# A change to a kernel

A Trainium2 kernel in raw Bass. Each change is traced through the code before it is run; then its result is given, and at the end why.

## The inputs

From the reference program:

~~~python
D_MODEL = 2048
BATCH = 1
SEQ = 256
DEPTH = 1
HEAD_DIM = 128
MIX_WIDTH = D_MODEL
N_HEADS = MIX_WIDTH // HEAD_DIM
N_HEADS_MOBA = N_HEADS // 2
N_HEADS_DIL = N_HEADS - N_HEADS_MOBA
W_MOBA = N_HEADS_MOBA * HEAD_DIM
W_DIL = N_HEADS_DIL * HEAD_DIM
QKV_SPLITS = (W_MOBA, 2 * W_MOBA, 3 * W_MOBA, 3 * W_MOBA + W_DIL, 3 * W_MOBA + 2 * W_DIL)
ROT_DIM = HEAD_DIM // 4
ROPE_THETA = 500000.0
MOBA_BLOCK = 256
MOBA_TOPK = 3
MOBA_QCHUNK = 32
DIL_PAIRS = ((128, 1), (512, 4), (2048, 16))
DIL_BLOCK = 128
D_FF = 4 * D_MODEL
CONV_WIDTH = 3
RMS_EPS = 1e-6
SCALE = HEAD_DIM ** -0.5
NEG = -1e30
kernel_name = 'hymba_moba_dilated_convffn_block'
_drawn_inputs = setup_inputs
def setup_inputs(seed: int = 0) -> dict:
    key = jax.random.key(seed)
    ks = jax.random.split(key, 14)
    f32 = jnp.float32
    def nrm(k, shape, scale):
        return jax.random.normal(k, shape, f32) * scale
    def gain(k, n):
        return 1.0 + 0.02 * jax.random.normal(k, (DEPTH, n), f32)
    return {
        'x': jax.random.normal(ks[0], (BATCH, SEQ, D_MODEL), f32),
        'positions': jnp.broadcast_to(jnp.arange(SEQ, dtype=jnp.int32), (BATCH, SEQ)),
        'attn_pre_g': gain(ks[1], D_MODEL),
        'w_qkv': nrm(ks[2], (DEPTH, D_MODEL, 3 * MIX_WIDTH), D_MODEL ** -0.5),
        'moba_out_g': gain(ks[3], W_MOBA),
        'dil_out_g': gain(ks[4], W_DIL),
        'w_o': nrm(ks[5], (DEPTH, MIX_WIDTH, D_MODEL), MIX_WIDTH ** -0.5),
        'attn_post_g': gain(ks[6], D_MODEL),
        'ffn_pre_g': gain(ks[7], D_MODEL),
        'w_gate': nrm(ks[8], (DEPTH, D_MODEL, D_FF), D_MODEL ** -0.5),
        'w_up': nrm(ks[9], (DEPTH, D_MODEL, D_FF), D_MODEL ** -0.5),
        'conv_w': nrm(ks[10], (DEPTH, CONV_WIDTH, D_FF), CONV_WIDTH ** -0.5),
        'conv_b': nrm(ks[11], (DEPTH, D_FF), 0.01),
        'w_down': nrm(ks[12], (DEPTH, D_FF, D_MODEL), D_FF ** -0.5),
        'ffn_post_g': gain(ks[13], D_MODEL),
    }
def setup_inputs(seed=0):
    import zlib
    import numpy as np
    out = dict(_drawn_inputs(seed))
    spreads = {}
    factors = {'moba_out_g': 17.632,
     'dil_out_g': 16.813,
     'attn_post_g': 3.406,
     'ffn_pre_g': 3.417,
     'conv_b': 24.02,
     'ffn_post_g': 16.659}
    for name, (base, spread) in spreads.items():
        noise = np.random.default_rng([zlib.crc32(name.encode()), seed]).standard_normal(out[name].shape)
        drawn = base * np.exp(spread * noise) if base else spread * noise
        out[name] = __import__('jax').numpy.asarray(drawn.astype(out[name].dtype))
    for name, factor in factors.items():
        out[name] = (out[name] * factor).astype(out[name].dtype)
    return out
~~~

## The kernel

This version passes the check below. Parts that the changes do not touch are left out, as marked.

~~~python
from contextlib import ExitStack
import concourse.bass as bass
from concourse import mybir
ALU = mybir.AluOpType
ACT = mybir.ActivationFunctionType
AX_X = mybir.AxisListType.X
F32 = mybir.dt.float32
F32R = mybir.dt.float32r
I32 = mybir.dt.int32
P = 128
SEQ = 256
D = 2048
DFF = 4 * D
DH = 128
# ... lines 15 to 17 left out
TT = SEQ // P
KT = D // P
FT = DFF // P
CHUNK = 512
# ... lines 22 to 24 left out
UNIT = 1024
RING = 4
CHUNK_UNITS = KT // 2
QUAD_UNITS = 3 * CHUNK_UNITS
OUT_CHUNKS = D // CHUNK
O_START = QUADS * QUAD_UNITS
O_UNITS = OUT_CHUNKS * CHUNK_UNITS
F_START = O_START + O_UNITS
F_ITERS = DFF // CHUNK
F_UNITS = 2 * CHUNK_UNITS
D_START = F_START + F_ITERS * F_UNITS
D_UNITS = 8
D_ITERS = FT // 4
KEYS = 3 * P
SCALE = float(DH) ** -0.5
EPS = 1e-6
ROT = DH // 4
# ... lines 42 to 48 left out
class Chain:
    def __init__(self, eng, sem):
        self.eng, self.sem, self.base, self.n = eng, sem, 0, 0
    def link(self, ins):
        ins.then_inc(self.sem, 1)
        self.n += 1
    def settle(self):
        self.eng.wait_ge(self.sem, self.base + self.n)
# ... lines 57 to 65 left out
def layer_kernel(nc, x, positions, attn_pre_g, w_qkv, moba_dil_g, w_o, attn_post_g, ffn_pre_g,
                 w_gate, w_up, conv, w_down, ffn_post_g, identity, score_mask, key_count,
                 rope_cols, out):
    with ExitStack() as ctx:
        def sb(name, shape, dt=F32):
            return ctx.enter_context(nc.sbuf_tensor(name, shape, dt))
        def sem(name):
            return ctx.enter_context(nc.semaphore(name))
# ... lines 74 to 77 left out
        w_hi = [sb(f"w_hi{s}", [P, UNIT], F32R) for s in range(RING)]
        w_lo = [sb(f"w_lo{s}", [P, UNIT], F32R) for s in range(RING)]
        ident = sb("ident", [P, P])
        ones = sb("ones", [P, P])
        diag = sb("diag", [P, TT, P])
        post_g = sb("post_g", [P, D])
        ffn_g = sb("ffn_g", [P, D])
        cols = sb("cols", [P, 3 * KT])
        conv_c = sb("conv_c", [P, 4, FT])
        rope_c = sb("rope_c", [ROT, 2])
        wait_carrier = sb("wait_carrier", [ROT, 1])
        rope_cos = sb("rope_cos", [ROT, SEQ])
        rope_sin = sb("rope_sin", [ROT, SEQ])
        rms_bc = sb("rms_bc", [P, SEQ])
        group_bc = sb("group_bc", [P, SEQ])
        minus_half = sb("minus_half", [P, TT])
        sumsq = sb("sumsq", [P, TT])
        var = sb("var", [P, TT])
        rms_row = sb("rms_row", [P, TT])
        y_sumsq = sb("y_sumsq", [P, TT, OUT_CHUNKS])
# ... lines 98 to 104 left out
        def place(name, shape, dt=F32, at=None):
            if at is not None:
                plan["at"] = at
            size = 4
            for n in shape[1:]:
                size *= n
            t = nc.alloc_sbuf_tensor_at(name, shape, dt, offset=arena_at + plan["at"])
            plan["at"] += size
            assert plan["at"] <= ARENA, (name, plan["at"])
            return t
# ... lines 115 to 126 left out
        mask_t = place("mask_t", [P, 2, KEYS])
        count_t = place("count_t", [P, 2, KEYS])
# ... lines 129 to 132 left out
        y_gain = place("y_gain", [P, TT, D], at=48 * KIB)
        aT = place("aT", [P, FT, SEQ], at=0)
        gates = [place(f"gate{s}", [P, SEQ]) for s in range(2)]
        conv_acc = [place(f"conv_acc{s}", [P, SEQ]) for s in range(2)]
        act_g = place("act_g", [P, CT, SEQ])
        a_hi = [place(f"a_hi{s}", [P, 2, SEQ], F32R) for s in range(2)]
        a_lo = [place(f"a_lo{s}", [P, 2, SEQ], F32R) for s in range(2)]
        trash = place("trash", [P, TT, D], at=0)
        y_out = place("y_out", [P, TT, D], at=0)
        angle = place("angle", [ROT, SEQ], at=48 * KIB)
# ... lines 143 to 153 stand in the diff
        s_stage = [sem(f"stage_full{s}") for s in range(RING)]
        s_hi = sem("w_hi_ready")
        s_lo = sem("w_lo_ready")
        s_used = sem("unit_used")
# ... lines 158 to 162 left out
        s_var = sem("var_ready")
        s_rms = sem("rms_ready")
# ... lines 165 to 169 left out
        s_angle = sem("angles_ready")
        s_sin = sem("sines_ready")
        s_table = sem("rope_tables_ready")
# ... lines 173 to 190 left out
        s_y_sq = sem("y_squared")
        s_y_out = sem("y_evacuated")
        s_gate_out = sem("gate_evacuated")
        s_conv = sem("conv_ready")
        s_gelu = sem("gelu_ready")
        s_gelu_rms = sem("gelu_scaled")
# ... lines 197 to 202 stand in the diff
        s_store = sem("result_stored")
        s_dve = sem("dve_steps")
        s_pool = sem("pool_steps")
# ... lines 206 to 208 left out
        o_last = {c: max(m for m, (cc, _) in enumerate(o_units) if cc == c) for c in range(OUT_CHUNKS)}
# ... lines 210 to 212 left out
        TAIL_END = TAIL_UNITS + RING - 1
# ... lines 214 to 225 left out
        DOWN_DONE = D_START + D_ITERS * D_UNITS
        x_rows = x.rearrange("(t p) d -> p t d", p=P)
        out_rows = out.rearrange("(t p) d -> p t d", p=P)
# ... lines 229 to 235 left out
        def _(sp):
            def load(rnd, s, src, parts):
                wait_from(sp, s_lo, 4 * rnd + s - 3)
                dst = stage[s][:, :].rearrange("p (a n) -> p a n", a=parts)
                sp.dma_start(dst, src).then_inc(s_stage[s], 16)
            for h in range(2):
                for t in range(TT):
                    sp.dma_start(resid[:, t, h * (D // 2):(h + 1) * (D // 2)],
                                 x_rows[:, t, h * (D // 2):(h + 1) * (D // 2)]).then_inc(s_x[h], 16)
            def load_quad(i):
                for part in range(3):
                    col = (i // CHUNKS_PER_GROUP) * (3 * GROUP_W) + part * GROUP_W \
                        + (i % CHUNKS_PER_GROUP) * CHUNK
                    for kp in range(CHUNK_UNITS):
# ... lines 250 to 256 stand in the diff
            for m, (c, kp) in enumerate(o_units):
                load((O_START + m) // RING, m % RING,
                     o_rows[:, 2 * kp:2 * kp + 2, c * CHUNK:(c + 1) * CHUNK], 2)
            with sp.Fori(0, F_ITERS) as i:
                for n in range(F_UNITS):
                    rows = gate_rows if n < CHUNK_UNITS else up_rows
                    kp = n % CHUNK_UNITS
                    load(i * (F_UNITS // RING) + F_START // RING + n // RING, n % RING,
                         rows[:, 2 * kp:2 * kp + 2, bass.ds(i * CHUNK, CHUNK)], 2)
            with sp.Fori(0, D_ITERS) as i:
# ... lines 267 to 275 stand in the diff
        @block.scalar
# ... lines 277 to 291 stand in the diff
                nc.scalar.copy(w_hi[s][:, :], stage[s][:, :]).then_inc(s_hi, 1)
            def residual_high(b, done, gain):
                act.wait_ge(s_xT, done + b + 1)
                for kk in range(2):
                    k = 2 * b + kk
                    nc.scalar.activation(hT_hi[:, k, :], bank[4 + b % 4][:, kk * SEQ:(kk + 1) * SEQ],
                                         ACT.Copy, scale=cols[:, gain + k:gain + k + 1]).then_inc(s_hT_hi, 1)
            def residual_sumsq():
                for t in range(TT):
                    nc.scalar.activation(trash[:, t, :], resid[:, t, :], ACT.Square,
                                         accum_out=sumsq[:, t:t + 1]).then_inc(s_sumsq, 1)
            def attend(i, n, at):
                for h in range(CT):
# ... lines 305 to 310 left out
                    if n == at[h] + 6:
                        act.wait_ge(s_pT, g + 1)
                        nc.scalar.copy(pT[:, :], bank[O_BANK][:, 0:KEYS]).then_inc(s_pT_out, 1)
                    if n == at[h] + 7:
                        act.wait_ge(s_pv, g + 1)
                        nc.scalar.copy(oT[:, bass.ds(g, 1), :],
                                       bank[O_BANK][:, 0:SEQ]).then_inc(s_o_out, 1)
                        nc.scalar.activation(o_sq[:, :], bank[O_BANK][:, 0:SEQ],
                                             ACT.Square).then_inc(s_o_out, 1)
            def v_rows(i):
                act.wait_ge(s_used, v_done(i))
                for t in range(TT):
                    nc.scalar.activation(V[:, t, :], bank[V_BANK + t][:, :], ACT.Copy,
                                         scale=rms_row[:, t:t + 1]).then_inc(s_v_out, 1)
            def mix_high(half):
# ... lines 326 to 344 stand in the diff
                    attend(i, n, ATTEND_AT)
# ... lines 346 to 351 stand in the diff
            def y_squares(c, t, b, signal):
                wait_from(act, signal, c * TT + t)
                nc.scalar.activation(chunk_trash[:, :], bank[b][:, :], ACT.Square,
                                     accum_out=y_sumsq[:, t, c:c + 1]).then_inc(signal, 1)
            for m in range(O_UNITS):
                high_part((O_START + m) // RING, m % RING)
# ... lines 358 to 364 left out
                for c in range(OUT_CHUNKS - 1):
                    if m == min(o_last[c] + 4, O_UNITS - 1):
                        act.wait_ge(s_used, y_done(c))
                        for t in range(TT):
                            y_squares(c, t, 2 * c + t, s_y_sq)
# ... lines 370 to 376 stand in the diff
                y_squares(c, t, 2 * c + t, s_y_sq)
            def ffn_gelu(i, n):
                j = n - 12
                if not 0 <= j < CT:
                    return
                wait_from(act, s_up_out, i * CT)
                act.wait_ge(s_conv, i * CT + j + 1)
                nc.scalar.activation(act_g[:, j, :], conv_acc[j % 2][:, :],
                                     ACT.Gelu_apprx_tanh).then_inc(s_gelu, 1)
# ... lines 386 to 391 stand in the diff
                if n >= RING:
                    high_part((F_START + n) // RING, n % RING)
                ffn_gelu(0, n)
            with act.Fori(1, F_ITERS) as i:
                for n in range(F_UNITS):
                    high_part(i * (F_UNITS // RING) + F_START // RING + n // RING, n % RING)
                    ffn_gelu(i, n)
            def down(i):
                for n in range(D_UNITS):
                    if n % 4 == 0:
                        kk = n // 4
                        wait_from(act, s_used, i * D_UNITS + (D_START + n - 4)
                                  if not (isinstance(i, int) and i == 0) else 0)
                        if isinstance(i, int) and i == 0:
                            act.wait_ge(s_up_out, 4)
                        nc.scalar.copy(a_hi[kk][:, :, :],
                                       aT[:, bass.ds(i * 4 + 2 * kk, 2), :]).then_inc(s_a_hi, 1)
                    high_part(i * (D_UNITS // RING) + D_START // RING + n // RING, n % RING)
            down(0)
# ... lines 411 to 420 stand in the diff
            nc.gpsimd.memset(ones[:, :], 1.0).then_inc(s_ones, 1)
            nc.gpsimd.memset(minus_half[:, :], -0.5).then_inc(s_half, 1)
            pool.wait_ge(s_half, 1)
            def inverse_root(k, dst=rms_row):
                pool.wait_ge(s_var, k + 1)
                nc.gpsimd.tensor_tensor(dst[:, :], var[:, :], minus_half[:, :], ALU.pow).then_inc(s_rms, 1)
            inverse_root(0)
            pool.wait_ge(s_table, 1)
            def rotate(idx, t, h):
# ... lines 430 to 434 left out
                nc.gpsimd.tensor_tensor(t[0:ROT, h, :], t[0:ROT, h, :], sh[:, :], ALU.add).then_inc(s_rope, 1)
# ... lines 436 to 444 left out
            inverse_root(1, group_row)
            rotate_quad(QUADS - 1)
            inverse_root(2, group_row)
            inverse_root(3)
            inverse_root(4)
            def scale_gelu(i, j):
                pool.wait_ge(s_gelu, i * CT + j + 1)
                nc.gpsimd.tensor_tensor(act_g[:, j, :], act_g[:, j, :], rms_bc[:, :],
                                        ALU.mult).then_inc(s_gelu_rms, 1)
            pool.wait_ge(s_bc_copied, 4)
# ... lines 455 to 461 stand in the diff
            def low_part(rnd, s):
                dve.wait_ge(s_hi, 4 * rnd + s + 1)
                wait_from(dve, s_used, 4 * rnd + s - 3)
                nc.vector.tensor_tensor(w_lo[s][:, :], stage[s][:, :], w_hi[s][:, :].bitcast(F32),
                                        ALU.subtract).then_inc(s_lo, 1)
            def residual_low(b, done, gain):
                dve.wait_ge(s_hT_hi, done + 2 * b + 2)
                for kk in range(2):
                    k = 2 * b + kk
                    nc.vector.scalar_tensor_tensor(
                        out=hT_lo[:, k, :], in0=bank[4 + b % 4][:, kk * SEQ:(kk + 1) * SEQ],
                        scalar=cols[:, gain + k:gain + k + 1], in1=hT_hi[:, k, :].bitcast(F32),
                        op0=ALU.mult, op1=ALU.subtract).then_inc(s_hT_lo, 1)
            def mean_square(width):
                nc.vector.tensor_scalar(var[:, :], sumsq[:, :], 1.0 / width, EPS,
                                        ALU.mult, ALU.add).then_inc(s_var, 1)
            def diagonals(k, factor=rms_row):
                dve.wait_ge(s_rms, k + 1)
                for t in range(TT):
                    nc.vector.tensor_scalar(diag[:, t, :], ident[:, :], factor[:, t:t + 1], None,
                                            ALU.mult).then_inc(s_diag, 1)
            def keep_broadcast(k, dst, b):
                dve.wait_ge(s_bc, k + 1)
                nc.vector.tensor_copy(dst[:, :], bank[b][:, 0:SEQ]).then_inc(s_bc_copied, 1)
# ... lines 486 to 493 left out
            chain.link(nc.vector.tensor_scalar(turns[:, :], turns[:, :], ROUND_MAGIC, None, ALU.subtract))
            chain.settle()
            for part in TWO_PI_PARTS:
                chain.link(nc.vector.scalar_tensor_tensor(out=angle[:, :], in0=turns[:, :], scalar=-part,
                                                          in1=angle[:, :], op0=ALU.mult, op1=ALU.add))
                chain.settle()
            chain.link(nc.vector.tensor_scalar(angle[:, :], angle[:, :], PI, -PI, ALU.min, ALU.max))
            chain.settle()
            chain.link(nc.vector.scalar_tensor_tensor(out=cos_arg[:, :], in0=angle[:, :], scalar=-1.0,
                                                      in1=angle[:, :], op0=ALU.mult, op1=ALU.max))
# ... lines 504 to 513 stand in the diff
                    if n == at[h] + 4:
                        dve.wait_ge(s_score, g + 1)
                        chain.link(nc.vector.tensor_tensor(masked[:, :], bank[S_BANK][:, 0:KEYS],
                                                           mask_t[:, group, :], ALU.add))
                        chain.settle()
                        for t, (a, b) in enumerate(((0, P), (P, KEYS))):
                            chain.link(nc.vector.tensor_reduce(row_max[:, t:t + 1], masked[:, a:b], AX_X,
                                                               ALU.max))
                        chain.settle()
                        nc.vector.tensor_scalar(neg_max[:, :], row_max[:, :], -SCALE, None,
                                                ALU.mult).then_inc(s_max, 1)
                    if n == at[h] + 5:
# ... lines 526 to 534 left out
                        for t, (a, b) in enumerate(((0, P), (P, KEYS))):
                            nc.vector.tensor_scalar(probs[:, a:b], probs[:, a:b], rden[:, t:t + 1], None,
                                                    ALU.mult).then_inc(s_prob, 1)
            def take_head(i, part, h):
                t, b, done, left = ((qT, Q_BANK, q_done, s_q_out), (kT, K_BANK, k_done, s_k_out))[part]
                dve.wait_ge(s_used, done(i))
                wait_from(dve, s_score, i * CT + (h - CT + 1)
                          if not (isinstance(i, int) and i == 0) else 0)
                nc.vector.tensor_tensor(t[:, h, :], bank[b + h // 2][:, (h % 2) * SEQ:(h % 2 + 1) * SEQ],
                                        rms_bc[:, :], ALU.mult).then_inc(left, 1)
# ... lines 545 to 560 left out
            def mix_heads(half):
                for k in range(half * CT, (half + 1) * CT):
                    nc.vector.scalar_tensor_tensor(out=oT[:, k, :], in0=oT[:, k, :],
                                                   scalar=cols[:, 2 * KT + k:2 * KT + k + 1],
                                                   in1=group_bc[:, :], op0=ALU.mult,
                                                   op1=ALU.mult).then_inc(s_mix, 1)
            def mix_low(half):
                dve.wait_ge(s_mix_hi, half + 1)
                sl = slice(half * CT, (half + 1) * CT)
                nc.vector.tensor_tensor(mixT_lo[:, sl, :], oT[:, sl, :], mixT_hi[:, sl, :].bitcast(F32),
                                        ALU.subtract).then_inc(s_mix_lo, 1)
            def quad(i):
                first = isinstance(i, int) and i == 0
                last = isinstance(i, int) and i == QUADS - 1
                for n in range(QUAD_UNITS):
# ... lines 576 to 581 stand in the diff
                    if first and n == 10:
                        diagonals(0)
                    if first and n == 11:
                        keep_broadcast(0, rms_bc, S_BANK)
# ... lines 586 to 596 left out
                    if not first:
                        attend(i, n, ATTEND_AT, 1 if last else 0)
                    for h in range(CT):
                        if n == Q_AT[h]:
                            take_head(i, 0, h)
# ... lines 602 to 607 stand in the diff
            chain.leave(QUADS - 2)
            quad(QUADS - 1)
            def take_y(c, t, k):
                dve.wait_ge(s_y_sq, k + 1)
                nc.vector.tensor_tensor(y_gain[:, t, c * CHUNK:(c + 1) * CHUNK], bank[2 * c + t][:, :],
                                        post_g[:, c * CHUNK:(c + 1) * CHUNK], ALU.mult).then_inc(s_y_out, 1)
            dve.wait_ge(s_gain, 32)
            for m in range(O_UNITS):
                low_part((O_START + m) // RING, m % RING)
# ... lines 617 to 623 left out
                    mix_heads(3)
                    mix_low(2)
                    mix_low(3)
                for c in range(OUT_CHUNKS - 1):
# ... lines 628 to 643 stand in the diff
                    nc.vector.scalar_tensor_tensor(out=resid[:, t, cs], in0=y_gain[:, t, cs],
                                                   scalar=rms_row[:, t:t + 1], in1=resid[:, t, cs],
                                                   op0=ALU.mult, op1=ALU.add).then_inc(s_resid, 1)
            def take_gate(i, n):
# ... lines 648 to 654 left out
                dve.wait_ge(s_used, gate_done(i))
# ... lines 656 to 659 left out
                nc.vector.tensor_tensor(gate[:, :], bank[GATE_BANK + j // 2][:, (j % 2) * SEQ:(j % 2 + 1) * SEQ],
                                        rms_bc[:, :], ALU.mult).then_inc(s_gate_out, 1)
# ... lines 662 to 666 left out
                chain.settle()
                nc.vector.scalar_tensor_tensor(out=acc[:, 2:SEQ], in0=gate[:, 0:SEQ - 2], scalar=col(0),
                                               in1=acc[:, 2:SEQ], op0=ALU.mult, op1=ALU.add).then_inc(s_conv, 1)
            def take_up(i, n):
                j = n - 3
                if not 0 <= j < CT:
                    return
                dve.wait_ge(s_used, up_done(i))
                dve.wait_ge(s_gelu_rms, i * CT + j + 1)
                nc.vector.tensor_tensor(aT[:, bass.ds(i * CT + j, 1), :],
# ... lines 677 to 687 stand in the diff
                    dve.wait_ge(s_sumsq, 2 * TT)
                    mean_square(D)
                if n == 10:
# ... lines 691 to 695 left out
            with dve.Fori(1, F_ITERS) as i:
# ... lines 697 to 702 left out
            def down(i):
                for n in range(D_UNITS):
                    if n % 4 == 0:
                        kk = n // 4
                        dve.wait_ge(s_a_hi, i * 2 + kk + 1)
                        nc.vector.tensor_tensor(a_lo[kk][:, :, :], aT[:, bass.ds(i * 4 + 2 * kk, 2), :],
                                                a_hi[kk][:, :, :].bitcast(F32), ALU.subtract).then_inc(s_a_lo, 1)
                    low_part(i * (D_UNITS // RING) + D_START // RING + n // RING, n % RING)
                    if isinstance(i, int) and i == 0 and n == RING - 1:
                        for j in range(CT):
                            take_up(F_ITERS - 1, 3 + j)
# ... lines 714 to 736 stand in the diff
                if b >= 4:
                    pe.wait_ge(s_hT_lo, b_done + 2 * (b - 4) + 2)
                for kk in range(2):
                    for t in range(TT):
                        k = 2 * b + kk
                        ins = nc.tensor.transpose(bank[4 + b % 4][:, kk * SEQ + t * P:kk * SEQ + (t + 1) * P],
                                                  resid[:, t, k * P:(k + 1) * P], ident[:, :])
                ins.then_inc(s_xT, 1)
            def broadcast(k, b):
                pe.wait_ge(s_diag, (k + 1) * TT)
                for t in range(TT):
                    ins = nc.tensor.matmul(bank[b][:, t * P:(t + 1) * P], ones[:, :], diag[:, t, :],
                                           start=True, stop=True)
                ins.then_inc(s_bc, 1)
            def column_unit(rnd, s, kp, first_bank):
                pe.wait_ge(s_lo, 4 * rnd + s + 1)
                for kk in range(2):
                    k = 2 * kp + kk
                    for j in range(CT):
# ... lines 756 to 761 left out
                        ins = nc.tensor.matmul(o, w_lo[s][:, w], hT_hi[:, k, :], start=False,
                                               stop=(k == KT - 1), skip_group_check=True)
                ins.then_inc(s_used, 1)
            def row_unit(rnd, s, kp, banks, hi, lo, last):
                pe.wait_ge(s_lo, 4 * rnd + s + 1)
                for kk in range(2):
                    k = 2 * kp + kk
                    w = slice(kk * CHUNK, (kk + 1) * CHUNK)
                    for t in range(TT):
                        ts = slice(t * P, (t + 1) * P)
                        o = bank[banks + t][:, :]
                        nc.tensor.matmul(o, lo[:, k, ts], w_hi[s][:, w], start=(k == 0), stop=False,
                                         skip_group_check=True)
                        nc.tensor.matmul(o, hi[:, k, ts], w_lo[s][:, w], start=False, stop=False,
                                         skip_group_check=True)
                        ins = nc.tensor.matmul(o, hi[:, k, ts], w_hi[s][:, w], start=False, stop=last and kk == 1,
                                               skip_group_check=True)
                ins.then_inc(s_used, 1)
            def attend(i, n, at):
                for h in range(CT):
                    g = i * CT + (h - CT)
                    hs = slice(h * DH, (h + 1) * DH)
# ... lines 784 to 791 left out
                    if n == at[h] + 4:
                        pe.wait_ge(s_o_out, 2 * g + 2)
                        for t in range(TT):
                            ins = nc.tensor.matmul(bank[O_BANK][:, bass.ds(g * 2 + (SSQ_COL + t), 1)],
                                                   o_sq[:, t * P:(t + 1) * P], ones[:, 0:1],
                                                   start=True, stop=True)
                        ins.then_inc(s_ssq, 1)
                for h in range(CT):
                    g = i * CT + (h - CT)
                    if n == at[h]:
                        pe.wait_ge(s_rope, i * (2 * CT) + (h - CT + 1))
                        o = bank[S_BANK]
# ... lines 804 to 806 left out
                    if n == at[h] + 2:
                        pe.wait_ge(s_prob, 2 * g + 2)
                        for j in range(3):
# ... lines 810 to 816 stand in the diff
                last = isinstance(i, int) and i == QUADS - 1
                for n in range(QUAD_UNITS):
                    rnd, s, kp = i * (QUAD_UNITS // RING) + n // RING, n % RING, n % CHUNK_UNITS
                    if first and n < KT // 2:
                        pe.wait_ge(s_hT_lo, 2 * n + 2)
                    if not first and n == 0:
                        pe.wait_ge(s_q_out, i * CT)
                    if not first and n == CHUNK_UNITS:
                        pe.wait_ge(s_k_out, i * CT)
                    if n == 2 * CHUNK_UNITS:
                        if first:
                            pe.wait_ge(s_hT_lo, KT)
                        else:
                            pe.wait_ge(s_v_out, i * TT)
                    if n < 2 * CHUNK_UNITS:
# ... lines 832 to 839 stand in the diff
                        broadcast(1, O_BANK)
                    if last and n == 2:
# ... lines 842 to 851 stand in the diff
                quad(i)
            quad(QUADS - 1)
            pe.wait_ge(s_mix_lo, 2)
            pe.wait_ge(s_q_out, QUADS * CT)
            for m, (c, kp) in enumerate(o_units):
# ... lines 857 to 866 left out
                row_unit((O_START + m) // RING, m % RING, kp, 2 * c, mixT_hi, mixT_lo, m == o_last[c])
                if m < TAIL_UNITS:
                    attend(QUADS, m, ATTEND_TAIL)
# ... lines 870 to 877 stand in the diff
                for n in range(F_UNITS):
                    if first and n < KT // 2:
                        pe.wait_ge(s_hT_lo, KT + 2 * n + 2)
                    if not first and n == 0:
                        pe.wait_ge(s_gate_out, i * CT)
                    if not first and n == CHUNK_UNITS:
# ... lines 884 to 919 stand in the diff
def _shape_constants():
    import numpy as np
    q, k = np.arange(SEQ)[:, None], np.arange(SEQ)[None, :]
    d = q - k
# ... lines 924 to 928 left out
    half = ROT // 2
    freq = (np.float32(500000.0) ** (-np.arange(half, dtype=np.float32) / np.float32(half))).astype(np.float32)
    rope = np.stack([np.tile(freq, 2), np.repeat(np.float32([-1, 1]), half)], axis=1).astype(np.float32)
    return np.eye(P, dtype=np.float32), mask, count.astype(np.float32), rope
def kernel(x, positions, attn_pre_g, w_qkv, moba_out_g, dil_out_g, w_o, attn_post_g,
# ... lines 934 to 937 left out
    identity, mask, count, rope = _shape_constants()
    conv = np.concatenate([np.asarray(conv_w)[0], np.asarray(conv_b)], axis=0)
# ... lines 940 to 965 left out
~~~

## The check

Each version is built for the chip and then run in the instruction-level simulator with its race detector on. The run must end, and the outputs must be finite and agree with the reference within bounds. A version can fail by a data race, a semaphore race, a deadlock, NaN or inf, wrong values, a read of memory that it has not written, or a refusal by the build. The simulator fills memory that was never written with NaN and refuses most reads of bytes that still belong to an earlier tile.

## Change 1, to the kernel above

~~~diff
--- before.py
+++ after.py
@@ -143,11 +143,13 @@
         turns = place("turns", [ROT, SEQ])
         cos_arg = place("cos_arg", [ROT, SEQ])
         pos_i = place("pos_i", [ROT, SEQ], I32)
-        bank = [ctx.enter_context(nc.psum_tensor(f"bank{b}", [P, CHUNK], F32)) for b in range(8)]
+        psum = ctx.enter_context(nc.psum_tensor("psum", [P, 8 * CHUNK], F32))
+        bank = [psum[:, b * CHUNK:(b + 1) * CHUNK] for b in range(8)]
         Q_BANK, K_BANK, V_BANK, S_BANK, O_BANK = 0, 2, 4, 6, 7
         GATE_BANK, UP_BANK = 0, 2
         SSQ_COL = KEYS
         s_x = [sem(f"x_loaded{h}") for h in range(2)]
+        s_boot = sem("boot_consts_loaded")
         s_const = sem("consts_loaded")
         s_rope_in = sem("rope_inputs_loaded")
         s_gain = sem("gain_rows_loaded")
@@ -197,6 +199,7 @@
         s_up_out = sem("up_evacuated")
         s_a_hi = sem("a_hi_ready")
         s_a_lo = sem("a_lo_ready")
+        s_first_rows = sem("first_token_tile_done")
         s_d_sq = sem("down_squared")
         s_d_out = sem("down_evacuated")
         s_res = sem("result_ready")
@@ -250,7 +253,16 @@
                         n = part * CHUNK_UNITS + kp
                         load(i * (QUAD_UNITS // RING) + n // RING, n % RING,
                              qkv_rows[:, 2 * kp:2 * kp + 2, bass.ds(col, CHUNK)], 2)
+            def load_constants():
+                sp.dma_start(cols[:, KT:2 * KT], ffn_pre_g).then_inc(s_const, 16)
+                sp.dma_start(cols[:, 2 * KT:3 * KT], moba_dil_g).then_inc(s_const, 16)
+                sp.dma_start(conv_c[:, :, :], conv).then_inc(s_const, 16)
+                sp.dma_start(mask_t[:, :, :], score_mask.rearrange("g p k -> p g k")).then_inc(s_const, 16)
+                sp.dma_start(count_t[:, :, :], key_count.rearrange("g p k -> p g k")).then_inc(s_const, 16)
+                sp.dma_start(post_g[:, :], attn_post_g.to_broadcast((P, D))).then_inc(s_gain, 16)
+                sp.dma_start(ffn_g[:, :], ffn_post_g.to_broadcast((P, D))).then_inc(s_gain, 16)
             load_quad(0)
+            load_constants()
             with sp.Fori(1, QUADS - 1) as i:
                 load_quad(i)
             load_quad(QUADS - 1)
@@ -267,9 +279,9 @@
                 for n in range(D_UNITS):
                     load(i * (D_UNITS // RING) + D_START // RING + n // RING, n % RING,
                          down_rows[:, bass.ds(i * 4 + n // 2, 1), (n % 2) * UNIT:(n % 2 + 1) * UNIT], 1)
-            for c in range(OUT_CHUNKS):
-                for t in range(TT):
-                    sp.wait_ge(s_res, c * TT + t + 1)
+            for t in range(TT):
+                for c in (0, 2):
+                    sp.wait_ge(s_res, t * OUT_CHUNKS + c + 1)
                     sp.dma_start(out_rows[:, t, c * CHUNK:(c + 1) * CHUNK],
                                  y_out[:, t, c * CHUNK:(c + 1) * CHUNK]).then_inc(s_store, 16)
             sp.wait_ge(s_store, 16 * OUT_CHUNKS * TT)
@@ -277,15 +289,8 @@
         def _(act):
             act.dma_start(pos_i[:, :], positions.to_broadcast((ROT, SEQ))).then_inc(s_rope_in, 16)
             act.dma_start(rope_c[:, :], rope_cols).then_inc(s_rope_in, 16)
-            act.dma_start(ident[:, :], identity).then_inc(s_const, 16)
-            act.dma_start(cols[:, 0:KT], attn_pre_g).then_inc(s_const, 16)
-            act.dma_start(cols[:, KT:2 * KT], ffn_pre_g).then_inc(s_const, 16)
-            act.dma_start(cols[:, 2 * KT:3 * KT], moba_dil_g).then_inc(s_const, 16)
-            act.dma_start(conv_c[:, :, :], conv).then_inc(s_const, 16)
-            act.dma_start(mask_t[:, :, :], score_mask.rearrange("g p k -> p g k")).then_inc(s_const, 16)
-            act.dma_start(count_t[:, :, :], key_count.rearrange("g p k -> p g k")).then_inc(s_const, 16)
-            act.dma_start(post_g[:, :], attn_post_g.to_broadcast((P, D))).then_inc(s_gain, 16)
-            act.dma_start(ffn_g[:, :], ffn_post_g.to_broadcast((P, D))).then_inc(s_gain, 16)
+            act.dma_start(ident[:, :], identity).then_inc(s_boot, 16)
+            act.dma_start(cols[:, 0:KT], attn_pre_g).then_inc(s_boot, 16)
             def high_part(rnd, s):
                 act.wait_ge(s_stage[s], 16 * (rnd + 1))
                 wait_from(act, s_used, 4 * rnd + s - 3)
@@ -326,19 +331,22 @@
                 act.wait_ge(s_mix, (half + 1) * CT)
                 nc.scalar.copy(mixT_hi[:, half * CT:(half + 1) * CT, :],
                                oT[:, half * CT:(half + 1) * CT, :]).then_inc(s_mix_hi, 1)
-            act.wait_ge(s_const, 16 * 7)
-            act.wait_ge(s_angle, 1)
-            nc.scalar.activation(rope_sin[:, :], angle[:, :], ACT.Sin).then_inc(s_sin, 1)
-            nc.scalar.activation(rope_cos[:, :], cos_arg[:, :], ACT.Sin).then_inc(s_sin, 1)
+            act.wait_ge(s_boot, 16 * 2)
             def quad(i):
                 for n in range(QUAD_UNITS):
                     if isinstance(i, int) and i == 0:
                         if n < KT // 2:
                             residual_high(n, 0, 0)
                         if n == 8:
+                            for h in range(2):
+                                act.wait_ge(s_x[h], 16 * TT)
                             residual_sumsq()
                     high_part(i * (QUAD_UNITS // RING) + n // RING, n % RING)
                     if isinstance(i, int) and i == 0:
+                        if n == 3:
+                            act.wait_ge(s_angle, 1)
+                            nc.scalar.activation(rope_sin[:, :], angle[:, :], ACT.Sin).then_inc(s_sin, 1)
+                            nc.scalar.activation(rope_cos[:, :], cos_arg[:, :], ACT.Sin).then_inc(s_sin, 1)
                         continue
                     if n == 3:
                         v_rows(i - 1)
@@ -346,6 +354,7 @@
                     if isinstance(i, int) and n in (10, 14):
                         mix_high((n - 10) // 4)
             quad(0)
+            act.wait_ge(s_const, 16 * 5)
             with act.Fori(1, QUADS - 1) as i:
                 quad(i)
             quad(QUADS - 1)
@@ -370,7 +379,7 @@
             def high_parts_ahead(n0, n1):
                 for n in range(n0, n1):
                     high_part((F_START + n) // RING, n % RING)
-            high_parts_ahead(0, RING)
+            high_parts_ahead(0, RING - 1)
             c = OUT_CHUNKS - 1
             act.wait_ge(s_used, y_done(c))
             for t in range(TT):
@@ -386,6 +395,8 @@
             for n in range(F_UNITS):
                 if n < KT // 2:
                     residual_high(n, KT // 2, KT)
+                if n == 1:
+                    high_parts_ahead(RING - 1, RING)
                 if n == 8:
                     act.wait_ge(s_resid, OUT_CHUNKS * TT)
                     residual_sumsq()
@@ -411,10 +422,24 @@
             act.wait_ge(s_up_out, FT)
             with act.Fori(1, D_ITERS) as i:
                 down(i)
+            def down_squares(t, half):
+                b = (t * OUT_CHUNKS + 2 * half) * CHUNK
+                nc.scalar.activation(trash[:, t, half * UNIT:(half + 1) * UNIT], psum[:, b:b + UNIT], ACT.Square,
+                                     accum_out=y_sumsq[:, t, half:half + 1]).then_inc(s_d_sq, 1)
+            act.wait_ge(s_first_rows, 1)
+            act.wait_ge(s_up_out, FT)
+            down_squares(0, 0)
+            act.wait_ge(s_d_out, 1)
+            down_squares(0, 1)
             act.wait_ge(s_used, DOWN_DONE)
-            for c in range(OUT_CHUNKS):
-                for t in range(TT):
-                    y_squares(c, t, (4 if c < 2 else 0) + 2 * (c % 2) + t, s_d_sq)
+            down_squares(1, 0)
+            act.wait_ge(s_d_out, 3)
+            down_squares(1, 1)
+            for t in range(TT):
+                for c in (1, 3):
+                    act.wait_ge(s_res, t * OUT_CHUNKS + c + 1)
+                    act.dma_start(out_rows[:, t, c * CHUNK:(c + 1) * CHUNK],
+                                  y_out[:, t, c * CHUNK:(c + 1) * CHUNK]).then_inc(s_store, 16)
         @block.gpsimd
         def _(pool):
             chain = Chain(pool, s_pool)
@@ -455,7 +480,10 @@
             with pool.Fori(0, F_ITERS) as i:
                 for j in range(CT):
                     scale_gelu(i, j)
-            inverse_root(5)
+            for t in range(TT):
+                pool.wait_ge(s_var, 6 + t)
+                nc.gpsimd.tensor_tensor(rms_row[:, t:t + 1], var[:, t:t + 1], minus_half[:, t:t + 1],
+                                        ALU.pow).then_inc(s_rms, 1)
         @block.vector
         def _(dve):
             chain = Chain(dve, s_dve)
@@ -504,10 +532,11 @@
             chain.settle()
             nc.vector.tensor_scalar(cos_arg[:, :], cos_arg[:, :], -1.0, 1.5707963267948966,
                                     ALU.mult, ALU.add).then_inc(s_angle, 1)
-            dve.wait_ge(s_sin, 2)
-            nc.vector.tensor_scalar(rope_sin[:, :], rope_sin[:, :], rope_c[:, 1:2], None,
-                                    ALU.mult).then_inc(s_table, 1)
-            dve.wait_ge(s_const, 16 * 7)
+            dve.wait_ge(s_boot, 16 * 2)
+            def sign_sines():
+                dve.wait_ge(s_sin, 2)
+                nc.vector.tensor_scalar(rope_sin[:, :], rope_sin[:, :], rope_c[:, 1:2], None,
+                                        ALU.mult).then_inc(s_table, 1)
             def attend(i, n, at, group):
                 for h in range(CT):
                     g = i * CT + (h - CT)
@@ -576,6 +605,8 @@
                     if first and n < KT // 2:
                         residual_low(n, 0, 0)
                     low_part(i * (QUAD_UNITS // RING) + n // RING, n % RING)
+                    if first and n == 5:
+                        sign_sines()
                     if first and n == 9:
                         dve.wait_ge(s_sumsq, TT)
                         mean_square(D)
@@ -602,6 +633,7 @@
                         if n == K_AT[h]:
                             take_head(i, 1, h)
             quad(0)
+            dve.wait_ge(s_const, 16 * 5)
             with dve.Fori(1, QUADS - 1) as i:
                 chain.enter(i, 1, 6 * CT)
                 quad(i)
@@ -628,16 +660,16 @@
                     if m == min(o_last[c] + 4, O_UNITS - 1):
                         for t in range(TT):
                             take_y(c, t, c * TT + t)
-            for n in range(RING):
+            for n in range(RING - 1):
                 low_part((F_START + n) // RING, n % RING)
             c = OUT_CHUNKS - 1
-            for t in range(TT):
-                take_y(c, t, c * TT + t)
+            dve.wait_ge(s_y_sq, OUT_CHUNKS * TT)
             chain.link(nc.vector.tensor_reduce(sumsq[:, :], y_sumsq[:, :, :], AX_X, ALU.add))
             chain.settle()
             mean_square(D)
+            take_y(c, 0, c * TT)
             dve.wait_ge(s_rms, 4)
-            dve.wait_ge(s_y_out, OUT_CHUNKS * TT)
+            dve.wait_ge(s_y_out, (OUT_CHUNKS - 1) * TT)
             def add_y(c):
                 cs = slice(c * CHUNK, (c + 1) * CHUNK)
                 for t in range(TT):
@@ -677,11 +709,18 @@
                                         bank[UP_BANK + j // 2][:, (j % 2) * SEQ:(j % 2 + 1) * SEQ],
                                         act_g[:, j, :], ALU.mult).then_inc(s_up_out, 1)
             add_y(0)
+            take_y(c, 1, c * TT + 1)
             for n in range(F_UNITS):
                 if n < KT // 2:
-                    if n % 2 == 0 and n // 2 + 1 < OUT_CHUNKS:
+                    if n in (2, 4):
+                        if n == 4:
+                            dve.wait_ge(s_y_out, OUT_CHUNKS * TT)
                         add_y(n // 2 + 1)
                     residual_low(n, KT, KT)
+                    if n == 0:
+                        add_y(1)
+                if n == 1:
+                    low_part((F_START + RING - 1) // RING, (RING - 1) % RING)
                 if n >= RING:
                     low_part((F_START + n) // RING, n % RING)
                 if n == 9:
@@ -714,23 +753,31 @@
             down(0)
             with dve.Fori(1, D_ITERS) as i:
                 down(i)
-            for c in range(OUT_CHUNKS):
-                cs = slice(c * CHUNK, (c + 1) * CHUNK)
-                for t in range(TT):
-                    dve.wait_ge(s_d_sq, c * TT + t + 1)
-                    nc.vector.tensor_tensor(y_out[:, t, cs], bank[(4 if c < 2 else 0) + 2 * (c % 2) + t][:, :],
-                                            ffn_g[:, cs], ALU.mult).then_inc(s_d_out, 1)
-            chain.link(nc.vector.tensor_reduce(sumsq[:, :], y_sumsq[:, :, :], AX_X, ALU.add))
-            chain.settle()
-            mean_square(D)
-            dve.wait_ge(s_rms, 6)
-            dve.wait_ge(s_d_out, OUT_CHUNKS * TT)
-            for c in range(OUT_CHUNKS):
-                cs = slice(c * CHUNK, (c + 1) * CHUNK)
-                for t in range(TT):
+            def take_down(t, half):
+                b = (t * OUT_CHUNKS + 2 * half) * CHUNK
+                hs = slice(half * UNIT, (half + 1) * UNIT)
+                nc.vector.tensor_tensor(y_out[:, t, hs], psum[:, b:b + UNIT], ffn_g[:, hs],
+                                        ALU.mult).then_inc(s_d_out, 1)
+            def finish_rows(t):
+                take_down(t, 1)
+                dve.wait_ge(s_d_sq, 2 * t + 1)
+                take_down(t, 0)
+                dve.wait_ge(s_d_sq, 2 * t + 2)
+                chain.link(nc.vector.tensor_reduce(sumsq[:, t:t + 1], y_sumsq[:, t, 0:2], AX_X, ALU.add))
+                chain.settle()
+                nc.vector.tensor_scalar(var[:, t:t + 1], sumsq[:, t:t + 1], 1.0 / D, EPS,
+                                        ALU.mult, ALU.add).then_inc(s_var, 1)
+                dve.wait_ge(s_rms, 6 + t)
+                dve.wait_ge(s_d_out, 2 * t + 2)
+                for c in range(OUT_CHUNKS):
+                    cs = slice(c * CHUNK, (c + 1) * CHUNK)
                     nc.vector.scalar_tensor_tensor(out=y_out[:, t, cs], in0=y_out[:, t, cs],
                                                    scalar=rms_row[:, t:t + 1], in1=resid[:, t, cs],
                                                    op0=ALU.mult, op1=ALU.add).then_inc(s_res, 1)
+            dve.wait_ge(s_first_rows, 1)
+            finish_rows(0)
+            dve.wait_ge(s_used, DOWN_DONE)
+            finish_rows(1)
         @block.tensor
         def _(pe):
             def transpose_residual(b, b_done):
@@ -810,7 +857,7 @@
                             ins = nc.tensor.transpose(bank[O_BANK][:, j * P:(j + 1) * P],
                                                       probs[:, j * P:(j + 1) * P], ident[:, :])
                         ins.then_inc(s_pT, 1)
-            pe.wait_ge(s_const, 16 * 7)
+            pe.wait_ge(s_boot, 16 * 2)
             pe.wait_ge(s_ones, 1)
             def quad(i):
                 first = isinstance(i, int) and i == 0
@@ -832,8 +879,10 @@
                         column_unit(rnd, s, kp, (Q_BANK, K_BANK)[n // CHUNK_UNITS])
                     else:
                         row_unit(rnd, s, kp, V_BANK, hT_hi, hT_lo, kp == CHUNK_UNITS - 1)
-                    if first and n < 4:
-                        transpose_residual(n + 4, 0)
+                    if first and n < 6:
+                        if n == 2:
+                            pe.wait_ge(s_x[1], 16 * TT)
+                        transpose_residual(n + 2, 0)
                     if first and n == 9:
                         broadcast(0, S_BANK)
                     if last and n == 0:
@@ -842,10 +891,8 @@
                         pe.wait_ge(s_bc_copied, 2)
                     if not first:
                         attend(i, n, ATTEND_AT)
-            for b in range(4):
-                if b == 0:
-                    for h in range(2):
-                        pe.wait_ge(s_x[h], 16 * TT)
+            pe.wait_ge(s_x[0], 16 * TT)
+            for b in range(2):
                 transpose_residual(b, 0)
             quad(0)
             with pe.Fori(1, QUADS - 1) as i:
@@ -870,8 +917,8 @@
             def transpose_updated(b):
                 pe.wait_ge(s_resid, (b // 2 + 1) * TT)
                 transpose_residual(b, KT)
-            pe.wait_ge(s_y_out, OUT_CHUNKS * TT)
-            for b in range(4):
+            pe.wait_ge(s_y_out, (OUT_CHUNKS - 1) * TT)
+            for b in range(2):
                 transpose_updated(b)
             def ffn(i):
                 first = isinstance(i, int) and i == 0
@@ -884,36 +931,57 @@
                         pe.wait_ge(s_up_out, i * CT)
                     column_unit(i * (F_UNITS // RING) + F_START // RING + n // RING, n % RING,
                                 n % CHUNK_UNITS, (GATE_BANK, UP_BANK)[n // CHUNK_UNITS])
-                    if first and n < 4:
-                        transpose_updated(n + 4)
+                    if first and n < 6:
+                        if n == 0:
+                            pe.wait_ge(s_y_out, OUT_CHUNKS * TT)
+                        transpose_updated(n + 2)
                     if first and n == 9:
                         broadcast(3, S_BANK)
             ffn(0)
             with pe.Fori(1, F_ITERS) as i:
                 ffn(i)
+            def down_rows_of(n, t, first):
+                kk, half, s, k = n // 4, n % 2, n % RING, (n // 2) % 2
+                ts = slice(t * P, (t + 1) * P)
+                for a, w in ((a_lo, w_hi), (a_hi, w_lo), (a_hi, w_hi)):
+                    for c in range(2):
+                        ins = nc.tensor.matmul(
+                            bank[t * OUT_CHUNKS + 2 * half + c], a[kk][:, k, ts],
+                            w[s][:, c * CHUNK:(c + 1) * CHUNK],
+                            start=(first and n < 2 and a is a_lo), stop=False, skip_group_check=True)
+                return ins
             def down(i):
                 first = isinstance(i, int) and i == 0
                 for n in range(D_UNITS):
-                    kk, half = n // 4, n % 2
-                    s = n % RING
+                    kk = n // 4
                     if n % 4 == 0:
                         pe.wait_ge(s_a_lo, i * 2 + kk + 1)
                     if first and n == 1:
                         pe.wait_ge(s_up_out, FT)
                     pe.wait_ge(s_lo, i * D_UNITS + (D_START + n + 1))
-                    k = (n // 2) % 2
                     for t in range(TT):
-                        ts = slice(t * P, (t + 1) * P)
-                        for a, w in ((a_lo, w_hi), (a_hi, w_lo), (a_hi, w_hi)):
-                            for c in range(2):
-                                ins = nc.tensor.matmul(
-                                    bank[(4 if half == 0 else 0) + 2 * c + t][:, :], a[kk][:, k, ts],
-                                    w[s][:, c * CHUNK:(c + 1) * CHUNK],
-                                    start=(first and n < 2 and a is a_lo), stop=False, skip_group_check=True)
+                        ins = down_rows_of(n, t, first)
                     ins.then_inc(s_used, 1)
             down(0)
-            with pe.Fori(1, D_ITERS) as i:
+            with pe.Fori(1, D_ITERS - 1) as i:
                 down(i)
+            i = D_ITERS - 1
+            for n in range(RING):
+                pe.wait_ge(s_a_lo, i * 2 + 1)
+                pe.wait_ge(s_lo, i * D_UNITS + (D_START + n + 1))
+                for t in range(TT):
+                    ins = down_rows_of(n, t, False)
+                ins.then_inc(s_used, 1)
+            for t in range(TT):
+                for n in range(RING, D_UNITS):
+                    if t == 0:
+                        pe.wait_ge(s_a_lo, i * 2 + 2)
+                        pe.wait_ge(s_lo, i * D_UNITS + (D_START + n + 1))
+                    ins = down_rows_of(n, t, False)
+                    if t == 1:
+                        ins.then_inc(s_used, 1)
+                if t == 0:
+                    ins.then_inc(s_first_rows, 1)
 def _columns(v):
     import numpy as np
     return np.ascontiguousarray(np.asarray(v).reshape(-1, P).T)
~~~

### Trace

1. The diff in order, by hunk.
   - PSUM becomes one `psum` tensor [128, 4096], with `bank[b]` as 512-column slices of it. New semaphores `s_boot` and `s_first_rows` appear.
   - SP gains `load_constants` after `load_quad(0)`, carrying five `s_const` and two `s_gain` loads. SP now stores only c = 0, 2.
   - ACT keeps the `ident` and `cols[0:KT]` loads on `s_boot`. The sines move to quad 0, n == 3, and `s_x` is awaited before `residual_sumsq`. The fourth ffn part is deferred. `down_squares` uses `trash`, and ACT stores c = 1, 3.
   - Pool takes the last inverse root per token tile.
   - DVE moves `sign_sines` to n == 5, reorders `take_y`/`add_y`, and gains `take_down` and `finish_rows`.
   - PE transposes two blocks ahead instead of four, uses a new down bank map, and splits its last iteration by token tile.

2. PSUM slices: eight 2 KiB banks make 16 KiB per partition, the whole of PSUM. Each matmul still targets one 512-column bank. `psum[:, b:b + UNIT]` reads two banks in one VectorE or ScalarE instruction; the Trainium skill's Advanced Engine Details allow one instruction to read several banks. `tensor_tensor` there has one PSUM input and one SBUF input, `ffn_g`. Legal.

3. Who waits for the moved constants? `ident` and `cols[0:KT]` are awaited by ACT, DVE and PE through `s_boot` >= 32. The five others are awaited by ACT and DVE after quad 0 through `s_const` >= 80. The printed quad 0 touches neither masks nor later columns: attention is skipped when `first`, and `residual_high(n, 0, 0)` uses gain 0. `post_g` stays behind `dve.wait_ge(s_gain, 32)`. Closed for the printed lines.

4. Sines: does moving them deadlock? ACT waits `s_angle` after `high_part` 3, and DVE raises it before its first `low_part`. DVE then waits `s_sin` 2 at n == 5, which ACT raises at n == 3. Pool waits `s_table` only after `inverse_root(0)`, whose `s_var` comes at DVE n == 9. No cycle.

5. Transposes in quad 0: b = 0, 1 run first, then b = n + 2 after unit n. Blocks 0..3 hold columns 0..1023, the half covered by `s_x[0]`. Block 4 comes at n = 2, after the wait on `s_x[1]`, reuses bank 4 and awaits `s_hT_lo` 2. The last, b = 7 at n = 5, awaits `s_hT_lo` 8, which unit 5 already exceeded with 12. Good.

6. FFN entry: `s_y_out` >= 6 frees banks 0..5, which suffices for b = 0, 1 (banks 4, 5) and unit 0 (gate banks 0, 1). Block 2 (bank 6) follows `s_y_out` 8.
   - `s_resid`: `add_y(0)` gives 2 for b = 0, 1. `add_y(1)` after `residual_low(0)` gives 4 for b = 2, 3. `add_y(2)` at n = 2 gives 6 for b = 4, and `add_y(3)` at n = 4 gives 8 for b = 6.
   - Each addition precedes the low part that needs its transpose. The deferred unit 3 is made on ACT and DVE at n == 1, before PE's unit 3. No cycle.

7. Down banks are `t * 4 + 2 * half + c`. Unit 0 writes 0, 1, 4, 5, so gate banks 0, 1 are now touched before the `s_up_out` wait at n == 1. Is the last gate evacuated? PE first waits `s_a_lo` >= 1 from a DVE instruction behind the last `take_gate` and its `chain.settle()`. The exact gate-to-accumulator wait is in left-out lines. Banks 2, 3 begin at n = 1, behind `s_up_out` FT. Each bank gets one `start`, on `a_lo` in its first unit.

8. Last down iteration, i = 15: units 0..3 raise `s_used` normally. Units 4..7 run for t = 0 without increments, then `s_first_rows` rises, then t = 1 raises `s_used`. Does a producer starve? Part u needs `s_used` >= u - 3, so units 4..7 need only units 0..3. The second `a_hi` copy needs just the units before this iteration. `DOWN_DONE` is reached. Banks 0..3 are read while PE writes 4..7, so no collision.

9. Tail order for t = 0. ACT runs `down_squares(0, 0)` on banks 0, 1 while DVE runs `take_down(0, 1)` on banks 2, 3, raising `s_d_out` to 1. DVE then waits `s_d_sq` 1 and runs `take_down(0, 0)`. ACT waits `s_d_out` 1 and runs `down_squares(0, 1)` on banks 2, 3. For t = 1 the values are `s_d_out` 3 and `s_d_sq` 3, 4. PSUM access is properly alternated.

10. Where do the squares go? `down_squares` writes `trash[:, t, half * UNIT:(half + 1) * UNIT]`. Placement: `trash = place("trash", [P, TT, D], at=0)` and `y_out = place("y_out", [P, TT, D], at=0)`. `place` sets `plan["at"] = at` and allocates at `arena_at + plan["at"]`, so both cover arena bytes 0..16383 with identical indices. The removed `y_squares` calls wrote `chunk_trash` instead.
   - Half 0, t = 0: squares land in bytes 0..4095, then `s_d_sq` 1, then `take_down(0, 0)` overwrites them with the product. Correct.
   - Half 1, t = 0: `take_down(0, 1)` writes products to bytes 4096..8191 and raises `s_d_out` to 1. ACT, released by that value, writes squares over the same bytes.
   - DVE waits `s_d_sq` 2 before the final add, so it reads `y_out[:, 0, 1024:2048]` after the overwrite. Half 1 of t = 1 repeats this at bytes 12288..16383, behind `s_d_out` 3 and `s_d_sq` 4.

11. Is that clobber a race? The write follows the product through `s_d_out`, and the read follows the write through `s_d_sq`. All accesses are ordered, so the detector has nothing here. The accumulated sums come from PSUM and stay right. The stored columns 1024..2047 become `rms * y * y + resid` instead of `rms * y * ffn_g + resid`; with gains near 16.7 and y of either sign, the difference is of order ten. Finite and wrong.

12. Remaining: older `aT` bytes under 0..16383 are tiles 0..15, consumed in down iterations 0..3 and ordered through `s_a_lo`, PE and `s_first_rows`. Pool's [128, 1] `pow` reads `var[:, t]` after `s_var` 6 + t. Stores wait `s_res` t * 4 + c + 1, matching DVE's order, and all eight reach `s_store` 128.

13. The one certain fault is the alias of `trash` and `y_out`: on every schedule the second half of each row is replaced by raw squares. The hand-overs are ordered and no cycle appears, so the forecast is a run that ends with finite, wrong outputs. A small doubt remains over left-out waits around the gates.

Verdict before the run: it gives wrong values (chance of passing: 4 in 100).

### Result

The version read memory that it had not written, or went out of bounds.

~~~text
RuntimeError: Attempt to read data for sbuf tensor y_out_76 (id: 73) accessed memory that's potentially conflicting with
  - trash_75 (line 111, 
~~~

## Trying a fix

Step 10 found this fault. The message, cut after `line 111,`, names `y_out_76` as the tensor read and `trash_75` as the conflict. The squares need bytes that hold no live product: the 16 KiB of `y_gain` at 48 KiB, whose contents `aT` has already replaced.

~~~diff
--- before.py
+++ after.py
@@ -425,5 +425,5 @@
             def down_squares(t, half):
                 b = (t * OUT_CHUNKS + 2 * half) * CHUNK
-                nc.scalar.activation(trash[:, t, half * UNIT:(half + 1) * UNIT], psum[:, b:b + UNIT], ACT.Square,
+                nc.scalar.activation(y_gain[:, t, half * UNIT:(half + 1) * UNIT], psum[:, b:b + UNIT], ACT.Square,
                                      accum_out=y_sumsq[:, t, half:half + 1]).then_inc(s_d_sq, 1)
             act.wait_ge(s_first_rows, 1)
~~~

`y_gain` covers 48 to 64 KiB of the arena, clear of `y_out`, so the products survive until the final add. The new overlap is with `aT` tiles 48 to 63. Their last reads end before `s_a_lo` reaches 32, which PE awaits before raising `s_first_rows`, and ACT awaits that. No count or allocation changes. What remains is a second fault in the stores or in left-out lines. Chance of passing: 88 in 100.

The patched version passed the check.

The pass confirms that the shared bytes of `trash` and `y_out` were the fault, and that no second one lay behind it under this check; the patched version was not run on a chip. The patch cures it: products and squares now lie in different bytes, with no wait added and no overlap given up. Placing `y_out` at 48 KiB instead, with the squares left in `trash`, is another place to mend by the printed offsets.

## Why change 1 failed

The rule that decides the case stands in the check's own text: most reads of bytes that still belong to an earlier tile are refused. A semaphore orders the foreign write and the read, but does not give the bytes back to the name that is read. Before the change the squares went to `chunk_trash`, so no write under another name came between the products and the final add.

By the code's order a chip would be harmed too: columns 1024 to 2047 would be stored as `rms * y * y + resid` (not run).

The trace in hindsight. Steps 9 and 10 hold, and they found the alias and the order of events. Step 11 went from "the detector has nothing here" to "Finite and wrong". It assumed that a read which semaphores order after the foreign write would execute. The simulator refuses such a read, so the run stops there, before any output is compared. Step 13 repeated the error: "a run that ends with finite, wrong outputs". The arithmetic of the wrong value holds for a machine without that refusal.

Step 10 also names what protected the passing kernel: "The removed `y_squares` calls wrote `chunk_trash` instead". The doubt of step 13 over left-out waits around the gates played no part in the failure, and the patched version passed with those lines as they were.

To carry over. When a change redirects a discarded output into a scratch tensor whose bytes overlap those of a live one, compare the bytes and the last writer's name before each read. Under this check, most reads through another name are refused even when semaphores order them.
